# A change to a kernel

A Trainium2 kernel in raw Bass. Each change is traced through the code before it is run; then its result is given, and at the end why.

## The inputs

From the reference program:

~~~python
D_MODEL = 1024
BATCH = 1
SEQ = 512
DEPTH = 1
HEAD_DIM = 128
MIX_WIDTH = D_MODEL
GDN_WIDTH = MIX_WIDTH // 2
RET_WIDTH = MIX_WIDTH - GDN_WIDTH
GDN_HEADS = GDN_WIDTH // HEAD_DIM
RET_HEADS = RET_WIDTH // HEAD_DIM
SHORT_CONV = 4
FFN_CONV = 3
D_FF = ((8 * D_MODEL // 3 + 255) // 256) * 256
CHUNK = 64
RET_ROPE_BASE = 10000.0
EPS = 1e-6
IN_SPLITS = (GDN_WIDTH, GDN_WIDTH, GDN_WIDTH, GDN_WIDTH, GDN_HEADS, GDN_HEADS,
             RET_WIDTH, RET_WIDTH, RET_WIDTH, RET_WIDTH)
IN_COLS = 4 * GDN_WIDTH + 2 * GDN_HEADS + 4 * RET_WIDTH
DEPTH_2 = 2
HEAD_DIM_2 = 64
Q_HEADS = 8
KV_HEADS = 2
GROUP = Q_HEADS // KV_HEADS
ATTN_WIDTH = Q_HEADS * HEAD_DIM_2
KV_WIDTH = KV_HEADS * HEAD_DIM_2
WINDOW = 128
BLOCK = 128
POOL_WIDTH = D_MODEL - ATTN_WIDTH
POOL_WINDOWS = (2, 4, 8, 16)
POOL_GROUPS = len(POOL_WINDOWS)
POOL_GC = POOL_WIDTH // POOL_GROUPS
EVEN_IN = ATTN_WIDTH + 2 * KV_WIDTH + ATTN_WIDTH + POOL_WIDTH + POOL_WIDTH
CONV_WIDTH = D_MODEL
CONV_K = 31
def setup_inputs(seed=0):
    out = dict(first_inputs(seed))
    for name, value in second_inputs(seed + 1).items():
        if name != "x":
            out[name + "_2"] = value
    return out
def setup_inputs(seed=0):
    import zlib
    import numpy as np
    out = dict(_drawn_inputs(seed))
    spreads = {}
    factors = {'gdn_norm_w': 4.504, 'mlp_norm_w': 2.939, 'a_sinks_2': 3.802, 'c_ln_b_2': 4.766}
    for name, (base, spread) in spreads.items():
        noise = np.random.default_rng([zlib.crc32(name.encode()), seed]).standard_normal(out[name].shape)
        drawn = base * np.exp(spread * noise) if base else spread * noise
        out[name] = __import__('jax').numpy.asarray(drawn.astype(out[name].dtype))
    for name, factor in factors.items():
        out[name] = (out[name] * factor).astype(out[name].dtype)
    return out
~~~

## The kernel

This version passes the check below. Parts that the changes do not touch are left out, as marked.

~~~python
import math
from contextlib import ExitStack
import numpy as np
import concourse.bass as bass
from concourse import mybir
P = 128
S = 512
D = 1024
KT = D // P
NB = S // P
H = 4
GW = H * P
# ... lines 13 to 26 left out
MUL, ADD, SUB = ALU.mult, ALU.add, ALU.subtract
# ... lines 28 to 35 left out
U1, U2, U3, U4, U5, U6, U7, U8 = 0, 32, 40, 84, 108, 126, 134, 158
UNITS = 166
M1, M2, M3, M4, M5, M6, M7, M8 = 0, 32, 40, 84, 92, 110, 118, 142
# ... lines 39 to 45 stand in the diff
        n += 3 if U6 <= 2 * q < U7 else 2
    return n
def acc_round(st):
    return st - (st > 6)
def build(nc, a, const, out):
    ctx = ExitStack()
    with ctx:
        base = (nc.sbuf_base + 31) // 32 * 32
        def at(name, shape, dt, off):
            return nc.alloc_sbuf_tensor_at(name, shape, dt, offset=base + off)
        def sem(name):
            return ctx.enter_context(nc.semaphore(name))
        RAW = at("raw", [P, 2, KT, 256], F32, 0)
        WH = at("w_hi", [P, 4, 4, P], F32R, 16384)
        WL = at("w_lo", [P, 4, 4, P], F32R, 24576)
        XA = at("x_a", [P, KT, 2, S], F32R, 32768)
        AR = 65536
        G = 204800
        IDENT = at("ident", [P, P], F32, G)
        ONES = at("ones", [P, P], F32, G + 512)
        RSTD = at("rstd", [P, S], F32, G + 1024)
# ... lines 67 to 71 left out
        RCOL = at("rstd_col", [P, NB], F32, G + 7200)
        CB = at("const_bias", [P, 4], F32, G + 7232)
# ... lines 74 to 76 left out
        RV = at("ret_v", [P, H, NB, P], F32, AR + 24576)
# ... lines 78 to 114 left out
        BETA = SM[:, 3, :]
# ... lines 116 to 123 left out
        RES = at("res", [P, KT, S], F32, AR)
        XB = at("x_b", [P, KT, 2, S], F32R, AR + 16384)
# ... lines 126 to 133 left out
        A3 = AR + 49152
        QS = at("q_s", [P, 4, S], F32, A3)
        KS = at("k_s", [P, S], F32, A3 + 8192)
        VS = at("v_s", [P, NB, P], F32, A3 + 10240)
        GA = at("ga", [P, 4, S], F32, A3 + 12288)
        GB = at("gb", [P, 4, S], F32, A3 + 20480)
# ... lines 140 to 145 left out
        UPD = at("u_pad", [P, 3, S + 16], F32, A3 + 75776)
        ITAB = at("inv_cnt", [P, 4, 16], F32, A3 + 82112)
        AS = at("att_small", [P, 8, 8], F32, A3 + 82368)
        SINK = at("sink", [P, QH], F32, A3 + 82624)
        SQ3 = at("sq3", [P, 2, S], F32, A3 + 82656)
        Y = at("y", [P, KT, S], F32, A3 + 57344)
        YT = at("y_t", [P, 2, S], F32, A3 + 75776)
        GPW = S + CK - 1
        GLU = at("glu", [P, KT, GPW], F32, A3)
        CV = at("conv", [P, KT, S], F32, A3 + 17344)
        GT3 = at("gate3", [P, KT, S], F32, A3 + 57344)
# ... lines 157 to 163 stand in the diff
        w_hi, w_lo = sem("w_hi_ready"), sem("w_lo_ready")
        half_done = sem("half_done")
        bank_free = sem("bank_free")
        op_src, op_hi, op_lo = sem("op_src"), sem("op_hi"), sem("op_lo")
        sq_ready, acc_done = sem("sq_ready"), sem("acc_done")
        stat_filled, rstd_ready = sem("stat_filled"), sem("rstd_ready")
        dchain, achain, gchain = sem("dve_step"), sem("act_step"), sem("pool_step")
        x_in, c_in, out_done = sem("x_in"), sem("const_in"), sem("out_done")
# ... lines 172 to 177 left out
        abt_filled, abt_ready, rcol_ready = sem("abt_filled"), sem("abt_ready"), sem("rcol_ready")
# ... lines 179 to 207 left out
        diag_ready, glu_ready = sem("tap_diag_ready"), sem("glu_ready")
        cv_filled, cv_ready = sem("conv_part_filled"), sem("conv_ready")
# ... lines 210 to 216 stand in the diff
        def vec(name, k=0):
            c = VEC_AT[name] + k
            return VEC[:, c:c + 1]
        @block.sync
        def _(sp):
# ... lines 222 to 228 stand in the diff
                    sp.dma_start(RAW[:, slot, k0:k0 + kn, :], rows(w, r0 + k0 * P, kn, c0)) \
                        .then_inc(raw_in[slot], 16)
            for b in range(NB):
                sp.dma_start(XTOK[:, b, :], a["x"][0, b * P:(b + 1) * P, :]).then_inc(x_in, 16)
            sp.dma_start(IDENT[:, :], const["ident"]).then_inc(c_in, 16)
# ... lines 234 to 244 left out
            w_in = a["w_in"][0]
# ... lines 246 to 253 left out
            sp.dma_start(ROWS[0:124, 4, :], dc[124:248, :]).then_inc(c_in, 16)
# ... lines 255 to 257 left out
            sp.dma_start(ALD[:, 0:4], a["gdn_a_log"][0].rearrange("(a n) -> a n", a=1)
                         .broadcast_to([P, 4])).then_inc(c2_in, 16)
            sp.dma_start(ALD[:, 4:8], a["gdn_dt_bias"][0].rearrange("(a n) -> a n", a=1)
                         .broadcast_to([P, 4])).then_inc(c2_in, 16)
            sp.dma_start(MASK[:, :], const["masks"]).then_inc(c2_in, 16)
            sp.dma_start(CS[:, :, :], const["cos_sin"]).then_inc(c2_in, 16)
            sp.dma_start(DR[:, :, :], const["ret_decay"]).then_inc(c2_in, 16)
            R = 4 * GW + 8
            starts = [512, 768, 0, 256, 1024, 1280, R + 1024, R + 1280, R, R + 512, R + 256, R + 768,
# ... lines 267 to 273 stand in the diff
                c0 = (p - 16) * 256
                for k0, r0 in ((0, GW), (4, 0)):
                    sp.dma_start(RAW[:, p % 2, k0:k0 + 4, :], rows(w_out, r0, 4, c0)) \
                        .then_inc(raw_in[p % 2], 16)
                if p == 17:
                    sp.wait_ge(op_lo, 16)
                    for b in range(NB):
                        sp.dma_start(XTOK2[:, b, :], a["x"][0, b * P:(b + 1) * P, :]).then_inc(x2_in, 16)
            w_up = a["w_up"][0]
            with sp.Fori(0, 11) as i:
                for s in range(2):
                    sp.wait_ge(w_lo, i * 8 + 4 * (U3 // 2 + s - 1))
# ... lines 286 to 293 left out
            for p in range(U5 // 2, U6 // 2):
                free_slot(p)
                j = p - U5 // 2
                if j in (0, 1, 3, 4):
                    c0 = (0 if j < 2 else 768) + 128 * ((j + 1) % 2 if j > 2 else j)
# ... lines 299 to 304 left out
                if j == 0:
                    sp.wait_ge(half_done, 2 * U5)
                    sp.dma_start(ALI[:, :, :], const["alibi"]).then_inc(ali_in, 16)
                    sp.dma_start(PW[:, :, :], a["b_pool_w_2"][0].rearrange("g c d -> c g d")) \
                        .then_inc(ali_in, 16)
                    sp.dma_start(ITAB[:, :, :], const["inv_cnt"]).then_inc(ali_in, 16)
                    sp.dma_start(SINK[:, :], a["a_sinks_2"][0].rearrange("(a n) -> a n", a=1)
                                 .broadcast_to([P, QH])).then_inc(ali_in, 16)
            w6 = a["ab_w_out_2"][0]
            for p in range(U6 // 2, U7 // 2):
                free_slot(p)
                c0 = (p - U6 // 2) * 256
                for kv in range(2):
                    sp.dma_start(RAW[kv * 64:(kv + 1) * 64, p % 2, 0:4, :],
                                 w6[kv * 256:(kv + 1) * 256, c0:c0 + 256]
# ... lines 320 to 350 stand in the diff
        def ring_half(w, n):
            w = w[:, n % 4, 0:half_k(n), :]
            return w.rearrange("p k (v d) -> p k v d", v=2) if by_heads(n) else w
        @block.gpsimd
        def _(gp):
            def split_lo(n, later=0):
                gp.wait_ge(w_hi, later + n + 1)
                nc.gpsimd.tensor_tensor(ring_half(WL, n), raw_half(n), f32(ring_half(WH, n)), SUB) \
                    .then_inc(w_lo, 1)
            def unit(u):
                split_lo(2 * u)
                split_lo(2 * u + 1)
# ... lines 363 to 397 left out
            for u in range(U4, UNITS):
                unit(u)
                k = u - U7 - 2
                if 0 <= k < KT:
                    if k == 0:
                        gp.wait_ge(half_done, 2 * U7)
                        gp.wait_ge(par_ready, 4)
                    n0, n1 = sum(PE_TAPS[:k]), sum(PE_TAPS[:k + 1])
                    nc.gpsimd.tensor_tensor(DG[:, n0:n1, :],
                                            IDENT[:, :].unsqueeze(1).broadcast_to([P, n1 - n0, P]),
                                            DCW[:, CK - (n1 - n0):CK, k].unsqueeze(2)
                                            .broadcast_to([P, n1 - n0, P]), MUL).then_inc(diag_ready, 1)
        @block.scalar
        def _(act):
            steps = [0]
            def step(ins):
                steps[0] += 1
# ... lines 415 to 421 stand in the diff
                    act.wait_ge(raw_in[p % 2], 16 * loads_before(p))
                    if n >= 4:
                        act.wait_ge(half_done, n - 3)
                else:
                    act.wait_ge(raw_in[p % 2], i * 32 + 16 * loads_before(p))
# ... lines 427 to 434 stand in the diff
                if k >= 2:
                    if st == 6:
                        act.wait_ge(ln_added, k - 1)
                    else:
                        act.wait_ge(acc_done, 8 * acc_round(st) + k - 1)
                nc.scalar.activation(dst, src, ACT.Square).then_inc(sq_ready, 1)
            def stat(st):
                if st == 6:
                    act.wait_ge(ln_added, KT)
                else:
                    act.wait_ge(stat_filled, acc_round(st) + 1)
                step(nc.scalar.activation(RSTD[:, :], PS[:, 6 if st == 6 else 7, :], ACT.Ln,
                                          bias=CB[:, 0:1], scale=1.0 / D))
                nc.scalar.activation(RSTD[:, :], RSTD[:, :], ACT.Exp, scale=-0.5).then_inc(rstd_ready, 1)
# ... lines 449 to 460 left out
            def values(c):
                act.wait_ge(tok_filled, 2 * c + 2)
                for h in range(H):
                    nc.scalar.activation(VB[:, h, :], PS[:, 5, h * P:(h + 1) * P], ACT.Copy,
                                         scale=BETA[:, 4 * c + h:4 * c + h + 1]).then_inc(tokv_ready, 1)
# ... lines 466 to 487 left out
            for u in range(U1, U2):
# ... lines 489 to 545 left out
                if u == 29:
                    act.wait_ge(bank_free, M1 + 28)
# ... lines 548 to 553 left out
                if u == 31:
                    weights_t(3)
# ... lines 556 to 561 stand in the diff
            act.wait_ge(o_ready, 4)
            nc.scalar.activation(RR[:, :, :], KQ[:, :, 1, :], ACT.Square).then_inc(rsq_ready, 1)
            act.wait_ge(rssq_filled, 3)
            step(nc.scalar.activation(RR[:, :, :], MX, ACT.Ln, bias=CB[:, 0:1], scale=1.0 / P))
            nc.scalar.activation(RR[:, :, :], RR[:, :, :], ACT.Exp, scale=-0.5).then_inc(rr_ready, 1)
            act.wait_ge(bank_free, M1 + 32)
            nc.scalar.activation(GT[:, 4:8, :], GT[:, 4:8, :], ACT.Silu).then_inc(gate_done, 1)
            for h in range(H):
                act.wait_ge(op_src, 12 + h + 1)
                operand_hi(KQ[:, h, 1, :], XA[:, 4 + h, 0, :], 1.0)
            def from_residual(k):
                act.wait_ge(bank_free, M2 + k + 1)
# ... lines 574 to 586 left out
            with act.Fori(0, 11) as i:
                for j in range(4):
# ... lines 589 to 593 left out
                    else:
                        act.wait_ge(ff_prod, i * 2 + j - 1)
                        nc.scalar.activation(ACTS[:, bass.ds(i * 2 + (j - 2), 1), 0, :]
                                             .rearrange("p a s -> p (a s)"), PRODF[:, j - 2, :], ACT.Copy) \
                            .then_inc(ff_hi, 1)
            for u in range(U4, U5 + 1):
                if u > U4 and (u - U4) % 6 == 0:
                    for k in (2 * ((u - U4) // 6) - 2, 2 * ((u - U4) // 6) - 1):
                        act.wait_ge(bank_free, M4 + k + 1)
# ... lines 603 to 608 stand in the diff
                operand_hi(RES[:, k, :], XA[:, k, 0, :], vec("pre0", k))
                square(3, k, RES[:, k, :], SQ3[:, k % 2, :])
            def probs(j):
                act.wait_ge(sc_ready, j + 1)
                lo = P if j < 2 else 0
                for t in range(4):
                    nc.scalar.activation(SB[:, j % 2, t, lo:256], SB[:, j % 2, t, lo:256], ACT.Exp,
                                         bias=AS[:, 1, t:t + 1], accum_out=AS[:, 2, t:t + 1]) \
                        .then_inc(p_exp, 1)
                nc.scalar.activation(AS[:, 3, 0:4], AS[:, 3, 0:4], ACT.Exp).then_inc(p_exp, 1)
            for u in range(U5, U6):
                splits(u)
# ... lines 621 to 626 stand in the diff
                    nc.scalar.activation(PTS[:, :, lo:2, :],
                                         PS[:, 6:8, :].rearrange("p b (t w i) -> p (b t) w i", t=2, w=2)
                                         [:, :, lo:2, :], ACT.Copy).then_inc(pt_ready, 1)
                if 0 <= j < 8:
                    probs(j)
                if 1 <= j <= 8:
                    b, kv = (j - 1) // 2, (j - 1) % 2
                    act.wait_ge(ov_filled, j)
                    nc.scalar.activation(MIXF[kv * HD2:(kv + 1) * HD2, 0:4, b * P:(b + 1) * P],
                                         PS[kv * HD2:(kv + 1) * HD2, 6, :]
                                         .rearrange("p (t i) -> p t i", t=4), ACT.Copy).then_inc(ov_taken, 1)
                if j == 9:
                    act.wait_ge(py_filled, 1)
                    for g in range(4):
                        nc.scalar.activation(PL[:, g, :], MX[:, g, :], ACT.Copy,
                                             scale=vec("pool_scale", g)).then_inc(py_taken, 1)
                    act.wait_ge(bank_free, M5 + 10)
                    nc.scalar.activation(GA[:, :, :], GA[:, :, :], ACT.Silu).then_inc(gate_done, 1)
                if j == 10:
                    for t in range(4):
                        act.wait_ge(op_src, 24 + t + 1)
                        operand_hi(MIXF[:, t, :], XB[:, t, 0, :], 1.0)
                if j >= 9:
# ... lines 650 to 655 stand in the diff
                act.wait_ge(op_src, 28 + g + 1)
                operand_hi(MIXF[:, 4 + g, :], XB[:, 4 + g, 0, :], 1.0)
            for u in range(U6, U7):
                splits(u)
                k = u - U6
# ... lines 661 to 666 stand in the diff
            for k in range(KT):
                act.wait_ge(op_src, 32 + k + 1)
                operand_hi(RES[:, k, :], XA[:, k, 0, :], vec("pre1", k))
                square(5, k, RES[:, k, :], SQ3[:, k % 2, :])
            stat(5)
            for u in range(U7, U8):
                splits(u)
                j = u - U7
                if j < 16 and j % 4 >= 2:
# ... lines 676 to 681 stand in the diff
            for k in range(KT):
                act.wait_ge(cm_taken, k + 1)
                square(6, k, CV[:, k, :], CT[:, k % 2, :])
            stat(6)
            for k in range(KT + 1):
                if k < KT:
                    act.wait_ge(ln_in, k + 1)
                    nc.scalar.activation(CV[:, k, :], CV[:, k, :], ACT.Silu, bias=vec("ln_b", k)) \
                        .then_inc(ln_done, 1)
# ... lines 691 to 710 stand in the diff
            steps = [0]
            late = [None]
            def step(ins):
                steps[0] += 1
# ... lines 715 to 721 stand in the diff
                    .then_inc(op_lo, 1)
            def accumulate(st, k, sq):
                n = 8 * acc_round(st) + k
                dve.wait_ge(sq_ready, 8 * st + k + 1)
                if k == 0:
                    v.tensor_copy(ACC[:, :], sq).then_inc(acc_done, 1)
                else:
                    dve.wait_ge(acc_done, n)
                    v.tensor_tensor(ACC[:, :], ACC[:, :], sq, ADD).then_inc(acc_done, 1)
# ... lines 731 to 823 left out
            for u in range(U1, U2):
# ... lines 825 to 871 left out
                if u == 16:
# ... lines 873 to 879 left out
                    v.scalar_tensor_tensor(out=T[:, :, :], in0=T[:, :, :], scalar=-1.0,
                                           in1=IDENT[:, :].unsqueeze(1).broadcast_to([P, 16, P]),
                                           op0=MUL, op1=ADD).then_inc(t2_ready, 1)
                if 18 <= u <= 23:
                    level(u - 18)
                if u in RET_GAP:
# ... lines 886 to 902 stand in the diff
                    v.tensor_tensor(GT[:, u - 24, :], PS[:, u % 4, :], RSTD[:, :], MUL).then_inc(bank_free, 1)
                if u == 1:
# ... lines 905 to 1012 left out
            def pool(g):
                src = UPD[:, 0, :]
                for i in range(g + 1):
                    dst = UPD[:, 1 + i % 2, :]
                    sh = 1 << i
                    step(v.tensor_tensor(dst[:, 16:], src[:, 16:], src[:, 16 - sh:16 + S - sh], ADD))
                    src = dst
                step(v.scalar_tensor_tensor(out=PL[:, g, :], in0=src[:, 16:], scalar=0.5 ** (g + 1),
                                            in1=UPD[:, 0, 16:], op0=MUL, op1=SUB))
                step(v.tensor_tensor(src[:, 16:32], src[:, 16:32], ITAB[:, g, :], MUL))
                v.tensor_tensor(PL[:, g, 0:16], src[:, 16:32], UPD[:, 0, 16:32], SUB).then_inc(pool_ready, 1)
            dve.wait_ge(ali_in, 64)
# ... lines 1025 to 1048 stand in the diff
                if n == 16:
                    dve.wait_ge(ov_taken, 8)
                    dve.wait_ge(gate_done, 3)
                    for t in range(4):
                        v.tensor_tensor(MIXF[:, t, :], MIXF[:, t, :], GA[:, t, :], MUL).then_inc(op_src, 1)
                    for t in range(4):
                        operand_lo(32 + t, MIXF[:, t, :], XB[:, t, 1, :], XB[:, t, 0, :])
            dve.wait_ge(py_taken, 4)
            for g in range(5):
                if g < 4:
                    dve.wait_ge(gate_done, 4 + g)
# ... lines 1060 to 1073 stand in the diff
                        accumulate(5, q, SQ3[:, q % 2, :])
            for k in range(KT):
                tile_done(U6 + k)
                v.tensor_copy(Y[:, k, :], PS[:, (M6 + k) % 4, :]).then_inc(bank_free, 1)
# ... lines 1078 to 1084 stand in the diff
            def taps(n, tiles):
                for _ in range(n):
                    if tap_at[0] == len(todo) or todo[tap_at[0]][0] >= tiles:
# ... lines 1088 to 1101 left out
            for u in range(U7, U8):
# ... lines 1103 to 1106 left out
                bank = PS[:, (M7 + n) % 4, :]
                dst = ABUF[:, n % 4, :] if n < 16 else GT3[:, n - 16, :]
# ... lines 1109 to 1124 left out
            for k in range(KT):
                v.scalar_tensor_tensor(out=CV[:, k, :], in0=PS[:, 7, :], scalar=-1.0 / D, in1=CV[:, k, :],
                                       op0=MUL, op1=ADD).then_inc(cm_taken, 1)
            dve.wait_ge(rstd_ready, 7)
            dve.wait_ge(gate_done, 16 - 1)
            for k in range(KT + 2):
                if k < KT:
                    v.scalar_tensor_tensor(out=CV[:, k, :], in0=CV[:, k, :], scalar=vec("ln_g", k),
                                           in1=RSTD[:, :], op0=MUL, op1=MUL).then_inc(ln_in, 1)
                if 1 <= k <= KT:
                    dve.wait_ge(ln_done, k)
                    v.tensor_tensor(CV[:, k - 1, :], CV[:, k - 1, :], GT3[:, k - 1, :], MUL) \
# ... lines 1137 to 1149 stand in the diff
            def operand(f):
                pe.wait_ge(op_hi, f + 1)
                pe.wait_ge(op_lo, f + 1)
            def three(out, w_hi_, w_lo_, x_hi_, x_lo_, first, last):
                mm(out, w_hi_, x_hi_, start=first, stop=False)
                mm(out, w_hi_, x_lo_, start=False, stop=False)
                return mm(out, w_lo_, x_hi_, start=False, stop=last)
            def half_unit(n, out, X, k0, kn, first, last, fill=None, later=None):
                for s_ in (w_hi, w_lo):
                    pe.wait_ge(s_, n + 1 if later is None else later + (n + 1))
                for k in range(kn):
                    if fill is not None:
                        operand(8 * fill + k0 + k)
                    ins = three(out, WH[:, n % 4, k, :], WL[:, n % 4, k, :],
# ... lines 1164 to 1187 stand in the diff
            def rstd_columns(n):
                pe.wait_ge(rstd_ready, n)
                for b in range(NB):
                    ins = mm(PS[:, 6, b:b + 1], RSTD[0:1, b * P:(b + 1) * P], ONES[0:1, 0:1],
                             start=True, stop=True)
                return ins
# ... lines 1194 to 1304 left out
            def ret_ssq(r):
# ... lines 1306 to 1308 left out
                for h in range(2):
                    ins = mm(PS[:, 4 + h, :], ONES[:, :], RR[:, 2 * r + h, :], start=True, stop=True)
# ... lines 1311 to 1317 stand in the diff
                    stat(0)
                if u == 3:
                    pe.wait_ge(ab_split, 2)
                    pe.wait_ge(rstd_ready, 1)
                    for k in range(KT):
                        ins = three(PS[0:8, 7, :], ABH[:, k, :], ABL[:, k, :], XA[:, k, 0, :], XA[:, k, 1, :],
# ... lines 1324 to 1429 left out
            with pe.Fori(0, 2) as i:
                for j in range(12):
                    g, t, o = j // 2 % 3, j % 2, j // 6
                    m = M4 + 2 * o + t
                    if g == 0:
                        pe.wait_ge(bank_free, i * 4 + (m - 3))
                    kn = 4 if g < 2 else 3
                    for hf in range(2):
                        half_unit(2 * (U4 + j) + hf, PS[:, m % 4, :], ACTS, 8 * g + kn * hf, kn,
                                  g == 0 and hf == 0, g == 2 and hf == 1, later=i * 24)
            stat(2)
            def probs_t(j):
# ... lines 1442 to 1447 stand in the diff
                                 SB[:, j % 2, t, w * P:(w + 1) * P], IDENT[:, :])
                ins.then_inc(pt_filled, 1)
# ... lines 1450 to 1460 left out
            def values(j):
# ... lines 1462 to 1464 left out
                for w in range(0 if b else 1, 2):
                    ins = mm(PS[r, 6, :], VS[:, b - 1 + w, r], PTS[:, :, w, :],
                             start=(w == (0 if b else 1)), stop=(w == 1))
# ... lines 1468 to 1485 stand in the diff
                    scores(j)
                if 1 <= j <= 8:
# ... lines 1488 to 1510 left out
                             start=(t == 0), stop=(t == n - 1))
                ins.then_inc(cv_filled, 1)
# ... lines 1513 to 1521 stand in the diff
            for k in range(KT):
                pe.wait_ge(cv_ready, k + 1)
                ins = mm(PS[:, 7, :], ONES[:, :], CV[:, k, :], start=(k == 0), stop=(k == KT - 1))
            ins.then_inc(cm_filled, 1)
            for k in range(KT):
# ... lines 1527 to 1544 stand in the diff
    masks = [(i <= j).astype(f), (j < i).astype(f), ((i % 2 == 1) & (j == i - 1)).astype(f)]
    for level in range(6):
# ... lines 1547 to 1588 left out
~~~

## The check

Each version is built for the chip and then run in the instruction-level simulator with its race detector on. The run must end, and the outputs must be finite and agree with the reference within bounds. A version can fail by a data race, a semaphore race, a deadlock, NaN or inf, wrong values, a read of memory that it has not written, or a refusal by the build. The simulator fills memory that was never written with NaN and refuses most reads of bytes that still belong to an earlier tile.

## Change 1, to the kernel above

~~~diff
--- before.py
+++ after.py
@@ -39,7 +39,27 @@
 PAIRS = UNITS // 2
 FILL = {1: 0, 2: 1, 3: 2, 5: 3, 6: 4, 7: 5, 8: 6}
 PE_TAPS = [6, 6, 6, 6, 6, 6, 8, 8]
+REST_BANK = [4, 5, 7, 6]
 RET_GAP = [19, 20, 23, 24]
+QUADS = (U2, U5, U6, U7)
+WIDE = (12, U8, U8 + 4)
+def unit_half(n):
+    for q in QUADS:
+        if 0 <= n - 2 * q < 8:
+            return q + (n - 2 * q) % 4, (n - 2 * q) // 4
+    return n // 2, n % 2
+def halves_when_done(u):
+    for q in QUADS:
+        if 0 <= u - q < 4:
+            return 2 * q + 5 + u - q
+    for q in WIDE:
+        if 0 <= u - q < 4:
+            return 2 * q + 8
+    return 2 * u + 2
+def wide(u):
+    return any(0 <= u - q < 4 for q in WIDE)
+def split_when_free(p):
+    return 4 * p - 2 if 2 * (p - 2) in QUADS else 4 * (p - 1)
 def loads_before(p):
     n = 0
     for q in range(p % 2, p + 1, 2):
@@ -157,7 +177,9 @@
         DG = at("tap_diag", [P, sum(PE_TAPS), P], F32, AR + 16384)
         ABUF = at("a_buf", [P, 4, S], F32, A3 + 41920)
         CT = at("c_t", [P, 2, S], F32, A3 + 50112)
-        OTOK = at("out_tok", [P, NB, D], F32, A3 + 17344)
+        REST = at("x_by_token", [P, NB, D], F32, A3)
+        YTOK = at("y_by_token", [P, NB, D], F32, A3 + 57344)
+        WPOST = at("post_w", [P, D], F32, A3 + 75776)
         PS = ctx.enter_context(nc.psum_tensor("ps", [P, 8, S], F32))
         MX = PS[:, 4:8, :]
         raw_in = [sem("raw_in0"), sem("raw_in1")]
@@ -210,7 +232,10 @@
         ln_added = sem("ln_square_added")
         ln_in, ln_done = sem("ln_in"), sem("ln_silu")
         cm_filled, cm_taken = sem("mean_filled"), sem("mean_taken")
-        ot_filled, ot_ready = sem("out_t_filled"), sem("out_t_ready")
+        vt_filled, vt_ready = sem("att_v_filled"), sem("att_v_ready")
+        wpost_in, y_done, ysq_done = sem("post_w_in"), sem("y_block_done"), sem("y_squared")
+        yss_ready, ysd_ready = sem("y_sum_ready"), sem("y_deviation_ready")
+        rest_filled, rest_taken, ot_ready = sem("x_t_filled"), sem("x_t_taken"), sem("out_ready")
         block = ctx.enter_context(nc.Block())
         def f32(ap):
             return ap.bitcast(F32)
@@ -222,7 +247,12 @@
             def rows(w, r0, n, c0):
                 return w[r0:r0 + n * P, bass.ds(c0, 256)].rearrange("(k p) c -> p k c", p=P)
             def free_slot(p):
-                sp.wait_ge(w_lo, 4 * (p - 1))
+                sp.wait_ge(w_lo, split_when_free(p))
+            def wide_pair(p, w, r0, c0):
+                for k in (0, 2):
+                    sp.dma_start(RAW[:, p % 2, 2 * k:2 * k + 4, :].rearrange("p (k t) c -> p k (t c)", t=2),
+                                 w[r0 + k * P:r0 + (k + 2) * P, c0:c0 + 512]
+                                 .rearrange("(k p) c -> p k c", p=P)).then_inc(raw_in[p % 2], 16)
             def pair(p, slot, w, c0, r0=0, n=8):
                 m = n // 2
                 for k0, kn in ((0, m), (m, n - m)):
@@ -267,7 +297,10 @@
                       R + 1536, R + 1792, 1536, 1792]
             for p in range(2, 16):
                 free_slot(p)
-                pair(p, p % 2, w_in, starts[p])
+                if wide(2 * p):
+                    wide_pair(p, w_in, (p - 6) * 512, starts[6])
+                else:
+                    pair(p, p % 2, w_in, starts[p])
             w_out = a["w_out"][0]
             for p in range(16, 20):
                 free_slot(p)
@@ -320,31 +353,41 @@
                                  .rearrange("(t d) c -> d t c", d=HD2)).then_inc(raw_in[p % 2], 16)
                 sp.dma_start(RAW[:, p % 2, 4:8, :], rows(w6, 512, 4, c0)).then_inc(raw_in[p % 2], 16)
             w7 = a["c_w_in_2"][0]
-            with sp.Fori(0, 4) as i:
-                for s in range(2):
-                    sp.wait_ge(w_lo, i * 8 + 4 * (U7 // 2 + s - 1))
-                    pair(0, (U7 // 2 + s) % 2, w7, i * 256 + s * D)
+            for p in range(U7 // 2, U7 // 2 + 8):
+                free_slot(p)
+                j = p - U7 // 2
+                pair(p, p % 2, w7, (j // 2) * 256 + (j % 2) * D)
+                if j == 2:
+                    sp.wait_ge(op_src, 40)
+                    sp.dma_start(WPOST[:, :], a["post_norm_2"][1:2, :].broadcast_to([P, D])) \
+                        .then_inc(wpost_in, 16)
             for p in range(U7 // 2 + 8, U8 // 2):
                 free_slot(p)
                 pair(p, p % 2, w7, 2 * D + (p - U7 // 2 - 8) * 256)
             w8 = a["c_w_out_2"][0]
             for p in range(U8 // 2, PAIRS):
                 free_slot(p)
-                pair(p, p % 2, w8, (p - U8 // 2) * 256)
+                j = p - U8 // 2
+                wide_pair(p, w8, (j % 2) * 512, (j // 2) * 512)
             for b in range(NB):
-                sp.wait_ge(ot_ready, KT)
-                sp.dma_start(out[0, b * P:(b + 1) * P, :], OTOK[:, b, :]).then_inc(out_done, 16)
-            sp.wait_ge(out_done, 16 * NB)
+                for g in range(2):
+                    sp.wait_ge(ot_ready, 2 * b + g + 1)
+                    sp.dma_start(out[0, b * P:(b + 1) * P, g * 512:(g + 1) * 512],
+                                 YTOK[:, b, g * 512:(g + 1) * 512]).then_inc(out_done, 16)
+            sp.wait_ge(out_done, 32 * NB)
         def half_k(n):
-            u = n // 2
+            u = unit_half(n)[0]
             return 3 if U4 <= u < U5 and ((u - U4) // 2) % 3 == 2 else 4
         def by_heads(n):
-            u = n // 2
+            u = unit_half(n)[0]
             return U5 <= u < U5 + 4 or U5 + 6 <= u < U5 + 10
         def raw_half(n):
             kn = half_k(n)
-            r = RAW[:, (n // 4) % 2, kn * (n % 2):kn * (n % 2) + kn, :]
-            t = (n // 2) % 2
+            u, hf = unit_half(n)
+            if wide(u):
+                return RAW[:, (u // 2) % 2, 2 * (n % 4):2 * (n % 4) + 2, :].rearrange("p k (t c) -> p (k t) c", t=2)
+            r = RAW[:, (u // 2) % 2, kn * hf:kn * hf + kn, :]
+            t = u % 2
             if by_heads(n):
                 return r.rearrange("p k (v t d) -> p k v t d", v=2, t=2)[:, :, :, t, :]
             return r[:, :, t * P:(t + 1) * P]
@@ -415,7 +458,7 @@
                 ins.then_inc(achain, 1)
                 act.wait_ge(achain, steps[0])
             def split_hi(n, i=None):
-                p = n // 4
+                p = unit_half(n)[0] // 2
                 if n >= UNITS * 2:
                     return
                 if i is None:
@@ -427,8 +470,11 @@
                     act.wait_ge(half_done, i * 8 + n - 3)
                 nc.scalar.activation(ring_half(WH, n), raw_half(n), ACT.Copy).then_inc(w_hi, 1)
             def splits(u):
+                if u not in QUADS:
+                    split_hi(2 * u + 3)
+                split_hi(2 * u + 4)
+            def split_early(u):
                 split_hi(2 * u + 3)
-                split_hi(2 * u + 4)
             def operand_hi(src, dst, scale):
                 nc.scalar.activation(dst, src, ACT.Copy, scale=scale).then_inc(op_hi, 1)
             def square(st, k, src, dst):
@@ -556,6 +602,7 @@
                     new_values(3)
                     outputs(3)
             act.wait_ge(half_done, 2 * U2)
+            split_early(U2)
             for h in range(H):
                 act.wait_ge(op_src, 8 + h + 1)
                 operand_hi(RV[:, h, :, :].rearrange("p b i -> p (b i)"), XA[:, h, 0, :], 1.0)
@@ -603,6 +650,7 @@
                         square(2, k, RES[:, k, :], SQ4B[:, k % 2, :])
                 if u < U5:
                     splits(u)
+            split_early(U5)
             stat(2)
             for k in range(KT):
                 act.wait_ge(op_src, 16 + k + 1)
@@ -621,6 +669,10 @@
                 if u == U5:
                     stat(3)
                 j = u - (U5 + 6)
+                if j == 0:
+                    act.wait_ge(vt_filled, 1)
+                    nc.scalar.activation(VS[:, :, :], PS[:, 7, :].rearrange("p (b d) -> p b d", b=NB),
+                                         ACT.Copy).then_inc(vt_ready, 1)
                 if 1 <= j <= 8:
                     act.wait_ge(pt_filled, j)
                     lo = 1 if j - 1 < 2 else 0
@@ -650,6 +702,7 @@
                     g = j - 9
                     act.wait_ge(bank_free, M5 + 14 + g + 1)
                     nc.scalar.activation(GB[:, g, :], GB[:, g, :], ACT.Silu).then_inc(gate_done, 1)
+            split_early(U6)
             act.wait_ge(bank_free, M5 + 18)
             nc.scalar.activation(GB[:, 3, :], GB[:, 3, :], ACT.Silu).then_inc(gate_done, 1)
             for g in range(4):
@@ -661,6 +714,7 @@
                 if k >= 1:
                     act.wait_ge(bank_free, M6 + k)
                     square(4, k - 1, Y[:, k - 1, :], SQ3[:, (k - 1) % 2, :])
+            split_early(U7)
             act.wait_ge(bank_free, M6 + KT)
             square(4, KT - 1, Y[:, KT - 1, :], SQ3[:, 1, :])
             stat(4)
@@ -676,6 +730,7 @@
                     act.wait_ge(bank_free, M7 + j + 1)
                     nc.scalar.activation(ABUF[:, j % 4, :], ABUF[:, j % 4, :], ACT.Sigmoid) \
                         .then_inc(sig_done, 1)
+            split_hi(2 * U8 + 3)
             for k in range(KT):
                 act.wait_ge(bank_free, M7 + 16 + k + 1)
                 nc.scalar.activation(GT3[:, k, :], GT3[:, k, :], ACT.Silu).then_inc(gate_done, 1)
@@ -691,20 +746,32 @@
                 if k >= 1:
                     act.wait_ge(op_src, 40 + k)
                     operand_hi(CV[:, k - 1, :], XB[:, k - 1, 0, :], 1.0)
-            for u in range(U8, UNITS):
-                splits(u)
-                k = u - U8
-                if k >= 1:
-                    act.wait_ge(bank_free, M8 + k)
-                    square(7, k - 1, Y[:, k - 1, :], CT[:, (k - 1) % 2, :])
-            act.wait_ge(bank_free, M8 + KT)
-            square(7, KT - 1, Y[:, KT - 1, :], CT[:, 1, :])
-            stat(7)
-            for k in range(KT):
-                act.wait_ge(ot_filled, k + 1)
-                nc.scalar.activation(OTOK[:, :, k * P:(k + 1) * P],
-                                     PS[:, 4 + k % 4, :].rearrange("p (b f) -> p b f", b=NB), ACT.Copy) \
-                    .then_inc(ot_ready, 1)
+                if k >= 2:
+                    split_hi(2 * U8 + k + 2)
+            def x_by_token(k):
+                act.wait_ge(rest_filled, k + 1)
+                nc.scalar.activation(REST[:, :, k * P:(k + 1) * P],
+                                     PS[:, REST_BANK[k % 4], :].rearrange("p (b f) -> p b f", b=NB),
+                                     ACT.Copy).then_inc(rest_taken, 1)
+            def squares_by_token(g):
+                for b in range(NB):
+                    if b < NB - 1:
+                        act.wait_ge(y_done, 3 * g + b + 1)
+                    else:
+                        act.wait_ge(half_done, 2 * U8 + 8 * (g + 1))
+                    nc.scalar.activation(CT[:, b % 2, :], PS[:, (M8 + b) % 4, :], ACT.Square,
+                                         accum_out=AS[:, 0, 4 * g + b:4 * g + b + 1]).then_inc(ysq_done, 1)
+            for k in range(4):
+                x_by_token(k)
+            split_hi(2 * U8 + 11)
+            squares_by_token(0)
+            for k in range(4):
+                split_hi(2 * U8 + 12 + k)
+                x_by_token(4 + k)
+            squares_by_token(1)
+            act.wait_ge(yss_ready, 1)
+            nc.scalar.activation(AS[:, 2, 0:4], AS[:, 1, 0:4], ACT.Sqrt, bias=CB[:, 0:1], scale=1.0 / D) \
+                .then_inc(ysd_ready, 1)
         @block.vector
         def _(dve):
             v = nc.vector
@@ -715,7 +782,7 @@
                 ins.then_inc(dchain, 1)
                 dve.wait_ge(dchain, steps[0] if late[0] is None else late[0] + steps[0])
             def tile_done(u):
-                dve.wait_ge(half_done, 2 * (u + 1))
+                dve.wait_ge(half_done, halves_when_done(u))
             def operand_lo(f, src, dst_lo, dst_hi, scale=1.0):
                 dve.wait_ge(op_hi, f + 1)
                 v.scalar_tensor_tensor(out=dst_lo, in0=src, scalar=scale, in1=f32(dst_hi), op0=MUL, op1=SUB) \
@@ -886,17 +953,19 @@
                     ret_scores(RET_GAP.index(u))
                 if u in (24, 26, 28, 30):
                     keys((u - 24) // 2)
-                tile_done(u)
+                if not 12 <= u < 15:
+                    tile_done(u)
                 if u == 0:
                     dve.wait_ge(rstd_ready, 1)
                 if u < 12:
                     conv_tile(u)
-                elif u < 16:
-                    if u == 12:
-                        dve.wait_ge(rcol_ready, 1)
-                    v.tensor_tensor(RV[:, u - 12, :, :], PS[:, u % 4, :].rearrange("p (b d) -> p b d", b=NB),
-                                    RCOL[:, :].unsqueeze(2).broadcast_to([P, NB, P]), MUL) \
-                        .then_inc(bank_free, 1)
+                elif u < 15:
+                    pass
+                elif u == 15:
+                    dve.wait_ge(rcol_ready, 1)
+                    for b in range(NB):
+                        v.tensor_scalar(RV[:, :, b, :], PS[:, b, :].rearrange("p (h d) -> p h d", h=H),
+                                        RCOL[:, b:b + 1], None, MUL).then_inc(bank_free, 1)
                 elif u < 24:
                     rotate_tile(u)
                 else:
@@ -1025,24 +1094,15 @@
             for u in range(U5, U6):
                 n = u - U5
                 j = n - 6
-                if n == 1:
-                    dve.wait_ge(abt_filled, 2)
-                    v.tensor_copy(RCOL[:, :], PS[:, 6, 0:NB]).then_inc(rcol_ready, 1)
                 if 0 <= j < 8:
                     scores(j)
                 tile_done(u)
                 if n == 0:
                     dve.wait_ge(rstd_ready, 4)
                 bank = PS[:, (M5 + n) % 4, :]
-                if n == 5:
-                    dve.wait_ge(rcol_ready, 2)
-                    v.tensor_tensor(VS[:, :, :], bank.rearrange("p (b d) -> p b d", b=NB),
-                                    RCOL[:, :].unsqueeze(2).broadcast_to([P, NB, P]), MUL) \
-                        .then_inc(bank_free, 1)
-                else:
-                    dst = (QS[:, n, :] if n < 4 else KS[:, :] if n == 4 else GA[:, n - 6, :] if n < 10 else
-                           UPD[:, 0, 16:] if n < 14 else GB[:, n - 14, :])
-                    v.tensor_tensor(dst, bank, RSTD[:, :], MUL).then_inc(bank_free, 1)
+                dst = (QS[:, n, :] if n < 4 else KS[:, :] if n == 4 else SQ3[:, 0, :] if n == 5 else
+                       GA[:, n - 6, :] if n < 10 else UPD[:, 0, 16:] if n < 14 else GB[:, n - 14, :])
+                v.tensor_tensor(dst, bank, RSTD[:, :], MUL).then_inc(bank_free, 1)
                 if 10 <= n < 14:
                     dve.wait_ge(bank_free, M5 + n + 1)
                     pool(n - 10)
@@ -1060,14 +1120,14 @@
                     v.tensor_tensor(MIXF[:, 4 + g, :], PL[:, g, :], GB[:, g, :], MUL).then_inc(op_src, 1)
                 if g >= 1:
                     operand_lo(36 + g - 1, MIXF[:, 3 + g, :], XB[:, 3 + g, 1, :], XB[:, 3 + g, 0, :])
-            def post(st, name, f, yt, last):
+            def post(st, name, f, yt):
                 dve.wait_ge(rstd_ready, st + 1)
                 for k in range(KT + 1):
                     if k < KT:
                         step(v.scalar_tensor_tensor(out=yt[:, k % 2, :], in0=Y[:, k, :], scalar=vec(name, k),
                                                     in1=RSTD[:, :], op0=MUL, op1=MUL))
                         v.tensor_tensor(RES[:, k, :], RES[:, k, :], yt[:, k % 2, :], ADD).then_inc(op_src, 1)
-                    if k >= 1 and not last:
+                    if k >= 1:
                         q = k - 1
                         dve.wait_ge(op_src, 32 + k)
                         operand_lo(f + q, RES[:, q, :], XA[:, q, 1, :], XA[:, q, 0, :], vec("pre1", q))
@@ -1078,7 +1138,7 @@
                 if k >= 1:
                     accumulate(4, k - 1, SQ3[:, (k - 1) % 2, :])
             accumulate(4, KT - 1, SQ3[:, (KT - 1) % 2, :])
-            post(4, "post0", 40, YT, False)
+            post(4, "post0", 40, YT)
             step(v.memset(GLU[:, :, 0:CK - 1], 0.0))
             tap_at = [0]
             todo = [(k, i) for k in range(KT) for i in range(CK - PE_TAPS[k] + 1)]
@@ -1137,13 +1197,27 @@
                         .then_inc(op_src, 1)
                 if k >= 2:
                     operand_lo(48 + k - 2, CV[:, k - 2, :], XB[:, k - 2, 1, :], XB[:, k - 2, 0, :])
-            for k in range(KT):
-                tile_done(U8 + k)
-                v.tensor_copy(Y[:, k, :], PS[:, (M8 + k) % 4, :]).then_inc(bank_free, 1)
-                if k >= 1:
-                    accumulate(7, k - 1, CT[:, (k - 1) % 2, :])
-            accumulate(7, KT - 1, CT[:, 1, :])
-            post(7, "post1", 0, ABUF, True)
+            dve.wait_ge(wpost_in, 16)
+            for g in range(2):
+                for b in range(NB):
+                    if b < NB - 1:
+                        dve.wait_ge(y_done, 3 * g + b + 1)
+                    else:
+                        tile_done(U8 + 4 * g)
+                    v.tensor_tensor(YTOK[:, b, g * 512:(g + 1) * 512], PS[:, (M8 + b) % 4, :],
+                                    WPOST[:, g * 512:(g + 1) * 512], MUL).then_inc(bank_free, 1)
+            dve.wait_ge(ysq_done, 8)
+            v.tensor_tensor(AS[:, 1, 0:4], AS[:, 0, 0:4], AS[:, 0, 4:8], ADD).then_inc(yss_ready, 1)
+            dve.wait_ge(ysd_ready, 1)
+            step(v.reciprocal(AS[:, 3, 0:4], AS[:, 2, 0:4]))
+            dve.wait_ge(bank_free, M8 + 8)
+            dve.wait_ge(rest_taken, KT)
+            for b in range(NB):
+                for g in range(2):
+                    y = YTOK[:, b, g * 512:(g + 1) * 512]
+                    v.scalar_tensor_tensor(out=y, in0=y, scalar=AS[:, 3, b:b + 1],
+                                           in1=REST[:, b, g * 512:(g + 1) * 512],
+                                           op0=MUL, op1=ADD).then_inc(ot_ready, 1)
         @block.tensor
         def _(pe):
             mm, tr = nc.tensor.matmul, nc.tensor.transpose
@@ -1164,24 +1238,43 @@
                                 X[:, k0 + k, 0, :], X[:, k0 + k, 1, :],
                                 first and k == 0, last and k == kn - 1)
                 ins.then_inc(half_done, 1)
-            def unit(u, m, X, fill=None, later=None, mlater=None):
+            def unit(u, m, X, fill=None, later=None, mlater=None, midway=None):
+                for q in QUADS:
+                    if 0 <= u - q < 4:
+                        if u == q:
+                            for j in range(4):
+                                pe.wait_ge(bank_free, m + j - 3)
+                                half_unit(2 * q + j, PS[:, (m + j) % 4, :], X, 0, 4, True, False,
+                                          fill if j == 0 else None)
+                            if midway is not None:
+                                stat(midway)
+                        half_unit(2 * q + 4 + u - q, PS[:, m % 4, :], X, 4, 4, False, True,
+                                  fill if u == q else None)
+                        return
                 if m >= 4:
                     pe.wait_ge(bank_free, m - 3 if mlater is None else mlater + (m - 3))
                 out = PS[:, m % 4, :]
                 half_unit(2 * u, out, X, 0, 4, True, False, fill, later)
                 half_unit(2 * u + 1, out, X, 4, 4, False, True, fill, later)
-            def unit_by_token(u, m, X):
-                pe.wait_ge(bank_free, m - 3)
+            def wide_half(n, X, fill=None, last_of=None):
+                q0 = max(q for q in WIDE if q <= n // 2)
+                k = n - 2 * q0
+                m = q0 if q0 < U2 else M8 + q0 - U8
                 for s_ in (w_hi, w_lo):
-                    pe.wait_ge(s_, 2 * u + 2)
+                    pe.wait_ge(s_, n + 1)
+                if fill is not None:
+                    operand(8 * fill + k)
+                w, wl = (r[:, n % 4, :, :].rearrange("p t c -> p (t c)") for r in (WH, WL))
                 for b in range(NB):
-                    out = PS[:, m % 4, b * P:(b + 1) * P]
-                    for k in range(KT):
-                        r = (2 * u + k // 4) % 4
-                        xh, xl = (X[:, k, q, b * P:(b + 1) * P] for q in range(2))
-                        ins = three(out, xh, xl, WH[:, r, k % 4, :], WL[:, r, k % 4, :], k == 0, k == KT - 1)
-                        if b == NB - 1 and k % 4 == 3:
-                            ins.then_inc(half_done, 1)
+                    if k == 0:
+                        pe.wait_ge(bank_free, m + b - 3)
+                        if q0 == U8 + 4:
+                            pe.wait_ge(ysq_done, b + 1)
+                    xh, xl = (X[:, k, q, b * P:(b + 1) * P] for q in range(2))
+                    ins = three(PS[:, (m + b) % 4, :], xh, xl, w, wl, k == 0, k == KT - 1)
+                    if k == KT - 1 and b < NB - 1 and last_of is not None:
+                        ins.then_inc(last_of, 1)
+                ins.then_inc(half_done, 1)
             def stat(st):
                 pe.wait_ge(acc_done, 8 * (acc_round(st) + 1))
                 mm(PS[:, 7, :], ONES[:, :], ACC[:, :], start=True, stop=True).then_inc(stat_filled, 1)
@@ -1311,7 +1404,8 @@
                 ins.then_inc(rssq_filled, 1)
             for u in range(U1, U2):
                 if 12 <= u < 16:
-                    unit_by_token(u, u, XA)
+                    wide_half(2 * u, XA)
+                    wide_half(2 * u + 1, XA)
                 else:
                     unit(u, u, XA, fill=0 if u == 0 else None)
                 if u == 0:
@@ -1442,6 +1536,8 @@
                 pe.wait_ge(p_ready, j + 1)
                 if j >= 1:
                     pe.wait_ge(ov_taken, j)
+                else:
+                    pe.wait_ge(vt_ready, 1)
                 for t in range(4):
                     for w in range(1 if j < 2 else 0, 2):
                         ins = tr(PS[:, 6 + t // 2, (2 * (t % 2) + w) * P:(2 * (t % 2) + w + 1) * P],
@@ -1468,18 +1564,14 @@
                 ins.then_inc(ov_filled, 1)
             for u in range(U5, U6):
                 n = u - U5
-                if n == 5:
-                    unit_by_token(u, M5 + n, XA)
-                else:
-                    unit(u, M5 + n, XA, fill=3 if n == 0 else None)
-                if n == 0:
-                    stat(3)
-                if n == 1:
-                    rstd_columns(4).then_inc(abt_filled, 1)
+                unit(u, M5 + n, XA, fill=3 if n == 0 else None, midway=3)
                 j = n - 6
                 if j == 0:
                     pe.wait_ge(bank_free, M5 + 6)
-                    pe.wait_ge(rcol_ready, 2)
+                    pe.wait_ge(rstd_ready, 4)
+                    for b in range(NB):
+                        ins = tr(PS[:, 7, b * P:(b + 1) * P], SQ3[:, 0, b * P:(b + 1) * P], IDENT[:, :])
+                    ins.then_inc(vt_filled, 1)
                 if 1 <= j <= 8:
                     probs_t(j - 1)
                 if 0 <= j < 8:
@@ -1513,9 +1605,7 @@
             conv_after = {4 * (k // 2) + 4 + k % 2: k for k in range(KT - 2)}
             conv_after[20], conv_after[22] = KT - 2, KT - 1
             for n in range(24):
-                unit(U7 + n, M7 + n, XA, fill=5 if n == 0 else None)
-                if n == 0:
-                    stat(5)
+                unit(U7 + n, M7 + n, XA, fill=5 if n == 0 else None, midway=5)
                 if n in conv_after:
                     conv_part(conv_after[n])
             pe.wait_ge(rstd_ready, 6)
@@ -1527,18 +1617,24 @@
                 pe.wait_ge(sq_ready, 48 + k + 1)
                 ins = mm(PS[:, 6, :], ONES[:, :], CT[:, k % 2, :], start=(k == 0), stop=(k == KT - 1))
                 ins.then_inc(ln_added, 1)
-            for k in range(KT):
-                unit(U8 + k, M8 + k, XB, fill=6 if k == 0 else None)
-            stat(7)
-            for k in range(KT):
-                pe.wait_ge(op_src, 48 + k + 1)
+            def x_by_token(k):
                 if k >= 4:
-                    pe.wait_ge(ot_ready, k - 3)
-                if k == 3:
-                    pe.wait_ge(rstd_ready, 8)
+                    pe.wait_ge(rest_taken, k - 3)
                 for b in range(NB):
-                    ins = tr(PS[:, 4 + k % 4, b * P:(b + 1) * P], RES[:, k, b * P:(b + 1) * P], IDENT[:, :])
-                ins.then_inc(ot_filled, 1)
+                    ins = tr(PS[:, REST_BANK[k % 4], b * P:(b + 1) * P], RES[:, k, b * P:(b + 1) * P],
+                             IDENT[:, :])
+                ins.then_inc(rest_filled, 1)
+            pe.wait_ge(cm_taken, KT)
+            for k in range(3):
+                x_by_token(k)
+            pe.wait_ge(rstd_ready, 7)
+            x_by_token(3)
+            for g in range(2):
+                for k in range(KT):
+                    wide_half(2 * (U8 + 4 * g) + k, XB, fill=6 if g == 0 else None, last_of=y_done)
+                if g == 0:
+                    for k in range(4, KT):
+                        x_by_token(k)
 def constants():
     f = np.float32
     i, j = np.arange(P)[:, None], np.arange(P)[None, :]
~~~

### Trace

1. Hunks in order.
- Helpers: `REST_BANK`, `QUADS`, `WIDE`, `unit_half`, `halves_when_done`, `split_when_free`.
- `OTOK` is replaced by `REST` (A3), `YTOK` (A3+57344) and `WPOST` (A3+75776); nine new semaphores.
- SP: `free_slot`, `wide_pair`, the unrolled w7 loop with the `WPOST` load, eight stores.
- `raw_half` and `split_hi` follow `unit_half`.
- ACT: `split_early`, the `VS` copy out of bank 7, a new tail (`x_by_token`, `squares_by_token`, Sqrt).
- DVE: `tile_done`, `RV` by token, V into `SQ3[:, 0]`, a new tail.
- PE: quad units, `wide_half`, V transposes into bank 7, `x_by_token` into banks 4, 5, 7, 6.

2. Quad order, q = 32. Halves 64..71 map to (32,0), (33,0), (34,0), (35,0), (32,1)..(35,1). Pair 16 is read last by half 69, so `w_lo` >= 70; `split_when_free(18)` = 70. Pair 17 ends at half 71; p = 19 waits for 72. `halves_when_done(32)` = 69 is the count after half 68, unit 32's second half. Half 66 needs pair 17, whose slot frees at `w_lo` >= 64, before the quad. `split_early(32)` issues half 67 in place of the one `splits(32)` skips. The counts agree.

3. Wide halves. Unit 12: pair 6 loads rows 0..511 and pair 7 rows 512..1023, 512 columns each. Half 24+k reads RAW rows `2*(n%4)` and the next, one k-tile of 512 columns, flattened in the ring to 512. Banks (12+b)%4 = b match `PS[:, b, :]` on DVE. `bank_free` waits are 9..12; four increments at u == 15 give 16, and unit 16 waits for 13, the release of bank 0. For U8: halves 316..323 take pairs 79 and 80 (columns 0..511), 324..331 pairs 81 and 82. Each `wide_pair` posts two DMAs, as `pair` does. Banks are (142+b)%4 = 2, 3, 0, 1 on PE, ACT and DVE alike.

4. V path. Does DVE's write of `SQ3[:, 0]` at n == 5 meet the stat-3 squares? The last `accumulate` precedes PE's `stat(3)`, which precedes half_done 222 = `halves_when_done(110)`, and DVE waits on more than that. PE's transposes wait `bank_free` M5+6, the increment of that write, and `rstd_ready` 4, which releases bank 7. `probs_t(0)` waits `vt_ready` before it reuses banks 6 and 7. ACT at j == 0 has split through half 232; PE needs 229. No cycle.

5. `WPOST` covers A3+75776..79872, the bytes of `YT`. `op_src` 40 is raised by the eighth add of `post`; the eight adds raise 33..40 and each read of `YT` is one of them. DVE reads after `wpost_in` 16. Closed by that wait.

6. `REST` covers A3..A3+16384, inside `GLU` (17344 bytes). ACT writes it after waiting on `cm_taken`, which follows `cm_filled` and `cv_ready` 8, the end of the conv. `YTOK` aliases `GT3`; the gate multiplies feed `op_src` 48, then `op_hi` 56, then PE's last wide half, then `y_done`. Ordered. PE's `x_by_token` overwrites bank 7 after `cm_taken` 8 and bank 6 after `rstd_ready` 7. The release of banks 4 and 5 by the conv is in lines left out.

7. ACT split order in the tail. `splits(157)` gives 317 and 318, then 319; k = 2..8 gives 320..326, waiting half_done 317..323; then 327 waits 324. PE half 316+k needs `op_hi` 49+k, raised at loop trip k+1. At trip 2 ACT waits half_done 317, half 316, which needs `op_hi` 49 from trip 1. At trip 8 it waits 323, half 322, `op_hi` 55 from trip 7. Half 316 comes after PE's `x_by_token(0..3)`, which wait for no ACT copy. Then PE's `x_by_token(4..7)` wait `rest_taken` 1..4, raised by ACT before `split_hi(327)`. PE half 324 waits `ysq_done` b+1 from `squares_by_token(0)`. `split_hi(328)` waits 325. Every wait can be met.

8. Banks 2, 3, 0, 1 now have two readers. ACT: `act.wait_ge(y_done, 3 * g + b + 1)` then Square of `PS[:, (M8 + b) % 4, :]`. DVE: `dve.wait_ge(y_done, 3 * g + b + 1)` then `tensor_tensor` of the same whole bank. Neither waits for the other; for g = 1, b = 0 both are released by `y_done` 4 onto bank 2. The Trainium skill, "PSUM — Partial Sum Buffer", states that two engines on one bank and quadrant collide, read against read included. This overlap is possible on a schedule, not certain; whether the detector counts two reads is not stated.

9. `CT` as the scratch output of `squares_by_token`. Trips b = 0 and b = 2 both write `CT[:, 0, :]`, b = 1 and b = 3 both write `CT[:, 1, :]`. Between b = 0 and b = 2 ACT waits only on `y_done` 2 and 3. Does that imply the b = 0 Square has completed? `y_done` 3 comes from PE's matmuls for b = 2 in half 323, which depend on nothing from `squares_by_token(0)`. `ysq_done` is raised but ACT never waits on it, and `step` is not used. The old `square` waited on `acc_done` or `ln_added` before it reused a `CT` slot; that wait went with the removed block. So two ACT writes to the same 2 KiB per partition have no semaphore path between them, on every schedule. The queue is FIFO, which orders issue; the Trainium skill does not say that two ACT writes complete in order without a wait. Against the stat-6 use `CT` is ordered, through `ln_added` 8. From g = 0 to g = 1 the order exists through PE's `ysq_done` waits.

10. DVE tail. `AS[:, 1]` follows `ysq_done` 8; Sqrt follows `yss_ready`; the reciprocal is a `step`; the in-place `YTOK` update waits `bank_free` 150, the eighth multiply, and `rest_taken` 8. `AS[:, 0, 0:8]` gets eight separate accumulator columns. Stores wait `ot_ready` 2b+g+1, in DVE's order; `out_done` totals 128. Arithmetic: y·w / sqrt(sum/D + eps) + residual, as before. Operands: one PSUM input per DVE op, matmul outputs of 512 fp32.

11. Weighing. Counts, slots and banks in steps 2 to 7 close, so neither deadlock nor wrong indexing is expected. Two hazards remain, both in the tail and both from `squares_by_token`: the unordered repeat writes to `CT[:, b % 2, :]` (step 9), present on every schedule, and the ACT and DVE reads of one PSUM bank released by the same `y_done` value (step 8), possible at g = 0 and likely at g = 1. Both fall in the same class. The forecast is a data race, first met in `squares_by_token(0)`.

Verdict before the run: it fails with a data race (chance of passing: 30 in 100).

### Result

The version failed with a data race.

~~~text
PsumBankConflict: PSUM bank conflict (core 0): Activation READ(ps) and the earlier DVE READ(ps) both use PSUM bank 2, partitions 0-31, and nothing orders them: the earlier instruction is DVE instruction #1015 and engine Activation is only synchronized with DVE instructions through #1014.
Prior Instruction I-4300 : DVE TensorTensor wait:S[y_block_done]>=1 out=[dt.float32@y_by_token_134_set:[[4096, 128], [1, 512]]] in=[dt.float32@ps_set+1024:[[4096, 128], [1, 512]], dt.float32@post_w_135_set:[[1024, 128], [1, 512]]] op=AluOpType.mult  update:S[bank_free]++1
Current Instruction I-2427 : ACT Activation wait:S[y_block_done]>=1 out=[dt.float32@c_t_132_set:[[1024, 128], [1, 512]], dt.float32@att_small_122_set:[[64, 128], [1, 1]]] in=[dt.float32@ps_set+1024:[[4096, 128], [1, 512]], 0, 1, 0] func=ActivationFunctionType.Square  update:S[y_squared]++1
~~~

## Trying a fix

Step 8 found it: DVE #1015 and I-2427 both read PSUM bank 2 after `y_block_done` 1, Activation knowing DVE only through #1014. Each multiply must follow its bank's Square through `ysq_done`. Step 9's `CT` reuse gets the missing wait too, from b = 2.

~~~diff
--- before.py
+++ after.py
@@ -760,4 +760,6 @@
                     else:
                         act.wait_ge(half_done, 2 * U8 + 8 * (g + 1))
+                    if b >= 2:
+                        act.wait_ge(ysq_done, 4 * g + b - 1)
                     nc.scalar.activation(CT[:, b % 2, :], PS[:, (M8 + b) % 4, :], ACT.Square,
                                          accum_out=AS[:, 0, 4 * g + b:4 * g + b + 1]).then_inc(ysq_done, 1)
@@ -1205,4 +1207,5 @@
                     else:
                         tile_done(U8 + 4 * g)
+                    dve.wait_ge(ysq_done, 4 * g + b + 1)
                     v.tensor_tensor(YTOK[:, b, g * 512:(g + 1) * 512], PS[:, (M8 + b) % 4, :],
                                     WPOST[:, g * 512:(g + 1) * 512], MUL).then_inc(bank_free, 1)
~~~

All eight multiplies now follow the Square of the same bank, and both `CT` slots are reused only after their earlier write has completed. The new waits need counts 1..8 on DVE and 1, 2, 5, 6 on ACT. `squares_by_token(0)` waits for no DVE multiply, and PE's half 324 already needs `ysq_done` and `bank_free`, so no cycle appears. The remaining risk is a second fault in the output tail, which the first run never finished. Chance of passing: 81 in 100.

The patched version passed the check.

The run confirms that ordering each multiply after its bank's Square satisfies the detector; the patched version was not run on a chip. The wait follows the increment attached to the Square, so the patch cures the fault. It gives up reading one bank from both engines at once; different banks may still overlap. The `CT` wait was not tested alone, so the run does not show that it was needed.

## Why change 1 failed

The rule comes from the Trainium skill, "PSUM — Partial Sum Buffer": two engines on one bank and quadrant collide, read against read included. Before the change ACT squared `Y` in SBUF after `bank_free`, so DVE alone read these banks.

A chip would be harmed when the two reads overlap in time: the same page reports status 1004 and mostly wrong data for the colliding readers, near the edge of the overlap even without the status. Overlap is likely at g = 1, where `y_done` 4 releases both (not run).

The trace in hindsight. The forecast of a data race was right. Step 8 named the reported pair and the rule, but step 11 listed the `CT` rewrite beside it as the one "present on every schedule". The conflict comes first, at b = 0; the rewrite starts at b = 2.

Step 8's "possible on a schedule, not certain" and step 11's "possible at g = 0" are true of overlap in time but apply the wrong test: the missing order is missing on every schedule.

Step 4's "222 = `halves_when_done(110)`" is false: 216 + 5 + 2 = 223; the ordering still holds.

The first run settles that the detector counts two reads. Neither run settles step 9: the first stopped at the bank conflict, and the patched version orders the `CT` writes. Step 6 left banks 4 and 5 to left-out lines.

To carry over. When a change gives a PSUM bank a second reader on another engine in the same quadrant, check for a semaphore path between the two readers; both waiting on the same producer count does not order them, and two reads that overlap in time collide.
